# A change to a kernel

A Trainium2 kernel in raw Bass. Each change is traced through the code before it is run; then its result is given, and at the end why.

## The inputs

From the reference program:

~~~python
D_MODEL = 1024
BATCH = 1
SEQ = 512
DEPTH = 1
ATT_HEADS = 8
ATT_HEAD_DIM = 64
IDX_HEADS = 8
IDX_HEAD_DIM = 64
TOPK_MAX = 256
Q_BLOCK = 128
RET_HEADS = 4
RET_HEAD_DIM = 128
RET_CHUNK = 128
ROPE_THETA = 10000.0
ATT_WIDTH = ATT_HEADS * ATT_HEAD_DIM
RET_WIDTH = RET_HEADS * RET_HEAD_DIM
MIX_WIDTH = ATT_WIDTH + RET_WIDTH
IN_SPLITS = (ATT_WIDTH, ATT_WIDTH, ATT_WIDTH, IDX_HEADS * IDX_HEAD_DIM, IDX_HEAD_DIM, IDX_HEADS,
             RET_WIDTH, RET_WIDTH, RET_WIDTH, RET_WIDTH)
IN_WIDTH = sum(IN_SPLITS)
N_GROUPS = 4
EXPERTS_PER_GROUP = 8
N_EXPERTS = N_GROUPS * EXPERTS_PER_GROUP
EXPERT_TOPK = 2
D_EXPERT = 256
N_MOD = 6
EPS = 1e-6
kernel_name = 'hybrid_dsa_retention_hmoe_block'
_drawn_inputs = setup_inputs
def setup_inputs(seed: int = 0) -> dict:
    key = jax.random.key(seed)
    ks = jax.random.split(key, 20)
    f32 = jnp.float32
    nrm = lambda k, shape, s: jax.random.normal(k, shape, f32) * s
    L = DEPTH
    x = jax.random.normal(ks[0], (BATCH, SEQ, D_MODEL), f32)
    c = jax.random.normal(ks[1], (BATCH, D_MODEL), f32)
    positions = (jax.random.randint(ks[2], (BATCH, 1), 0, 1024) + jnp.arange(SEQ)[None, :]).astype(jnp.int32)
    return {
        'x': x,
        'c': c,
        'positions': positions,
        'g_pre_mix': 1.0 + nrm(ks[3], (L, D_MODEL), 0.05),
        'w_ada': nrm(ks[4], (L, D_MODEL, N_MOD * D_MODEL), 0.5 * D_MODEL ** -0.5),
        'b_ada': nrm(ks[5], (L, N_MOD * D_MODEL), 0.02),
        'w_in': nrm(ks[6], (L, D_MODEL, IN_WIDTH), D_MODEL ** -0.5),
        'w_out': nrm(ks[7], (L, MIX_WIDTH, D_MODEL), MIX_WIDTH ** -0.5),
        'g_post_mix': 1.0 + nrm(ks[8], (L, D_MODEL), 0.05),
        'g_pre_ffn': 1.0 + nrm(ks[9], (L, D_MODEL), 0.05),
        'w_group': nrm(ks[10], (L, D_MODEL, N_GROUPS), D_MODEL ** -0.5),
        'b_group': nrm(ks[11], (L, N_GROUPS), 0.01),
        'w_expert': nrm(ks[12], (L, D_MODEL, N_EXPERTS), D_MODEL ** -0.5),
        'b_expert': nrm(ks[13], (L, N_EXPERTS), 0.01),
        'w_gate_exp': nrm(ks[14], (L, N_EXPERTS, D_MODEL, D_EXPERT), D_MODEL ** -0.5),
        'w_up_exp': nrm(ks[15], (L, N_EXPERTS, D_MODEL, D_EXPERT), D_MODEL ** -0.5),
        'w_down_exp': nrm(ks[16], (L, N_EXPERTS, D_EXPERT, D_MODEL), D_EXPERT ** -0.5),
        'g_post_ffn': 1.0 + nrm(ks[17], (L, D_MODEL), 0.05),
    }
def setup_inputs(seed=0):
    import zlib
    import numpy as np
    out = dict(_drawn_inputs(seed))
    spreads = {}
    factors = {'b_group': 3.057, 'b_expert': 2.802, 'g_post_ffn': 3.832}
    for name, (base, spread) in spreads.items():
        noise = np.random.default_rng([zlib.crc32(name.encode()), seed]).standard_normal(out[name].shape)
        drawn = base * np.exp(spread * noise) if base else spread * noise
        out[name] = __import__('jax').numpy.asarray(drawn.astype(out[name].dtype))
    for name, factor in factors.items():
        out[name] = (out[name] * factor).astype(out[name].dtype)
    return out
~~~

## The kernel

This version passes the check below. Parts that the changes do not touch are left out, as marked.

~~~python
from contextlib import ExitStack
import math
import numpy as np
import concourse.bass as bass
from concourse import mybir
P = 128
D = 1024
S = 512
NB = S // P
KD = D // P
HEADS, DH = 8, 64
RHEADS, RDH = 4, 128
# ... lines 13 to 22 left out
MAGIC = 1.5 * 2.0 ** 23
TWO_PI = (6.28125, 0.0019350051879882812, 3.019916050268e-07)
HALF = P // 2
# ... lines 26 to 47 left out
GU_LANDED = {p: sum(64 if q in SOON else 32 for q in ORDER[:POS[p] + 1] if GU_SLOT[q] == GU_SLOT[p]) for p in ORDER}
# ... lines 49 to 52 left out
NOBODY = 8 * S
# ... lines 54 to 64 left out
I32 = mybir.dt.int32
U32 = mybir.dt.uint32
COL = {"qa": 0, "ka": 512, "va": 1024, "qi": 1536, "kw": 2048, "qr": 2120, "kr": 2632, "vr": 3144, "gr": 3656}
KW = DH + HEADS
KINDS = ["qi", "kw", "ka", "qa", "va", "qr", "kr", "vr", "gr"]
TURNED = ("qi", "kw", "ka", "qa", "qr", "kr")
def last_block(kind):
    return 0 if kind == "kw" else NB - 1
PROJECTED = [(kind, b) for kind in KINDS for b in range(last_block(kind) + 1)]
ITEMS = ([("ada", 0), ("ada", 1), ("ada", 2), ("ada", 3), ("in", "qi"), ("in", "kw"), ("ada", 4), ("in", "ka"),
          ("ada", 5), ("in", "qa"), ("ada", 6), ("in", "va"), ("ada", 7), ("in", "qr"), ("ada", 8), ("in", "kr"),
# ... lines 76 to 78 left out
ADA_BESIDE = {kind: 4 + i for i, kind in enumerate(k for k in KINDS if k != "kw")}
C_ID, C_CAUSAL, C_LT, C_ONES, C_TRIG, C_IOTA = 0, 128, 256, 384, 512, 516
# ... lines 81 to 85 left out
C_ZERO = C_EPS + 1
NCONST = C_ZERO + 1
def shape_constants():
    c = np.zeros((P, NCONST), np.float32)
    i = np.arange(P)
    c[:, C_ID:C_ID + P] = np.eye(P)
    c[:, C_CAUSAL:C_CAUSAL + P] = np.where(i[None, :] <= i[:, None], 0.0, NEG)
    c[:, C_LT:C_LT + P] = i[:, None] < i[None, :]
# ... lines 94 to 100 stand in the diff
    part, far, a, s = i // HALF, i // 32 % 2, i // 4 % 8, i % 4
    c[:, C_ROW:C_ROW + P] = 2 * (32 * far + 8 * s + a) + part + 1
    c[:, C_EPS] = EPS
    g = 1.0 - 2.0 ** (-5.0 - np.arange(RHEADS))
    diff = np.arange(S)[None, None, :] - i[:, None, None]
    decay = np.where(diff >= 0, np.exp(np.log(g)[None, :, None] * np.maximum(diff, 0)), 0.0) * RDH ** -0.5
    pair = (np.arange(NB)[None, :, None] * P + i[:, None, None]) * 2 + np.arange(2)[None, None, :]
    c[:, C_PAIR:C_PAIR + 2 * NB] = pair.reshape(P, 2 * NB) - NOBODY
    e = np.arange(NE)
    c[:, C_KEY:C_KEY + NE] = NE - 1 - e + np.where(e < FIXED, 2.0 * NE * S * (FIXED - e), 0.0)
    return c, decay.reshape(P, RHEADS * S).astype(np.float32)
IHEADS = [(b, h) for b in range(1, NB) for h in range(HEADS)]
AHEADS = [(b, h) for b in range(NB) for h in range(HEADS)]
class Plan:
    def __init__(self):
        self.bank, self.before, last = {}, {}, {}
        self.tp, self.sc, self.rope, self.unit, self.scores = {}, {}, {}, {}, 0
        self.v = {}
        def use(name, bank, width=1):
            self.bank[name] = bank
            self.before[name] = [last[b] for b in range(bank, bank + width) if b in last]
            for b in range(bank, bank + width):
# ... lines 123 to 139 left out
        idx_from, att_from, ret_from = units.index(("ka", 1)), units.index(("va", 0)), units.index(("gr", 0))
        for n, (s, b) in enumerate(units):
            name = ("unit", s, b)
            if (s, b) == ("ka", 0):
                use(("kwback",), 7)
            self.unit[name] = n
            use(name, n % 2)
            step(*name)
            if s in TURNED:
                self.rope[name] = len(self.rope)
# ... lines 150 to 178 left out
            if s in ("ka", "va", "kr") and b == NB - 1:
                m = {"ka": 2, "va": 3, "kr": 4}[s]
# ... lines 181 to 199 left out
        use(("table",), 7)
# ... lines 201 to 208 left out
def build(nc, t, out):
    plan = Plan()
    steps = plan.steps
    with ExitStack() as ctx:
        def sb(name, words, dt=F32, parts=P):
            return ctx.enter_context(nc.sbuf_tensor(name, [parts, words], dt))
        def sem(name):
            return ctx.enter_context(nc.semaphore(name))
        psum = ctx.enter_context(nc.psum_tensor("psum", [P, 8 * 512], F32))
        ps = [psum[:, i * 512:(i + 1) * 512] for i in range(8)]
        ring = sb("ring", RING * SLOT)
        xs = sb("xs", NB * D)
        hT = sb("hT", KD * S)
        work = sb("work", 4 * 2048 + 512)
        both_bufs = sb("both_bufs", 2048 + 2560)
        ropebuf, retbuf = both_bufs[:, 0:2048], both_bufs[:, 2048:4608]
        rows = sb("rows", 4 * D)
        accB, G1, S2, T2 = (rows[:, i * D:(i + 1) * D] for i in range(4))
        score = sb("score", P * (2 + 3 + 4))
        cst = sb("cst", NCONST)
# ... lines 229 to 234 left out
        ctl = sb("ctl", NOV + 1 + NE, I32)
        gix = sb("gix", 1, U32)
        six = sb("six", 1, U32)
        x3 = xs[:, :].rearrange("p (b d) -> p b d", b=NB)
        hT3 = hT[:, :].rearrange("p (k t) -> p k t", k=KD)
        ident = cst[:, C_ID:C_ID + P]
        ones = cst[:, C_ONES:C_ONES + P]
        qaT = work[:, 0:2048].rearrange("p (c t) -> p c t", c=4)
        kaT = work[:, 2048:4096].rearrange("p (c t) -> p c t", c=4)
        va = work[:, 4096:6144].rearrange("p (b e) -> p b e", b=NB)
        qiT = work[:, 6144:8192].rearrange("p (c t) -> p c t", c=4)
# ... lines 246 to 256 stand in the diff
        mixA = work[:, 6144:8192].rearrange("p (c t) -> p c t", c=4)
        Rsb = work[:, 0:2048].rearrange("p (b e) -> p b e", b=NB)
        def tail(s):
# ... lines 260 to 264 left out
        into.update(qr=qrT, kr=krT)
# ... lines 266 to 268 left out
        def gate_and_up(s):
            if s < RING:
                return ring[:, s * SLOT:s * SLOT + 2 * KD * F]
            return (rows[:, :], both_bufs[:, 0:2 * KD * F], xs[:, 0:2 * KD * F])[s - RING]
# ... lines 273 to 277 left out
        def cols(at, n):
            return sm[:, at:at + n]
# ... lines 280 to 304 left out
        x_ss, x_r, x_n = sem("x_ss"), sem("x_r"), sem("x_n")
        wout_done = sem("wout_done")
# ... lines 307 to 314 stand in the diff
        relu_ready, relu_used = sem("relu_ready"), sem("relu_used")
        mod_done, mod_ready = sem("mod_done"), sem("mod_ready")
        it_ready, kw_out = sem("it_ready"), sem("kw_out")
# ... lines 318 to 359 left out
        h2_dram = nc.dram_tensor("h2_rows", [S, D], F32, kind="Internal").ap()
        st_dram = nc.dram_tensor("norm_rows", [2, D], F32, kind="Internal").ap()
        y_dram = nc.dram_tensor("pair_rows", [2 * S, D], F32, kind="Internal").ap()
# ... lines 363 to 376 left out
        def bank(use):
            return ps[plan.bank[use]]
        def read_out(use):
# ... lines 380 to 384 left out
            if use == ("kwback",):
                return rope_ab, plan.rope[("unit", "ka", 0)] + 1
            if use in plan.rope:
                return rope_ab, plan.rope[use] + 1
            if use in plan.v:
                return v_ready, plan.v[use] + 1
            if kind == "unit":
# ... lines 392 to 400 left out
                    "rank": lambda: (early_ready, 1),
                    "wout": lambda: (mix_n, use[1] + 1)}[kind]()
# ... lines 403 to 408 stand in the diff
            if kind == "ada":
                return ada_done, what + 1
            if kind == "in":
                return unit_done, plan.unit[("unit", what, last_block(what))] + 1
            return wout_done, NB
        def rotated(kind):
            return roped, plan.rope[("unit", kind, last_block(kind))] + 1
# ... lines 416 to 423 stand in the diff
            return evac, plan.tp[use] + 1 - KD
        XG = [work[:, (4 + i) * D:(5 + i) * D] for i in range(GATHERS)]
        XT = [hT[:, (2 + i) * KD * P:(3 + i) * KD * P].rearrange("p (k c) -> p k c", k=KD) for i in range(2)]
# ... lines 427 to 431 left out
        YG = [room[:, i * 2 * D:(i + 1) * 2 * D].rearrange("p (j d) -> p j d", j=2)
              for room in (rows, both_bufs) for i in range(2)]
        BLANK = score[:, 0:D]
        SEL = [score[:, i * S:(i + 1) * S] for i in range(DIRECT)]
        SUM_BANK, SUMMED = (2, 4, 0, 6), 2
# ... lines 437 to 443 left out
        def load_half(sp, e, s, part, signal):
            w = KD * F // 2
            at = gate_and_up(s)
            for m, weights in enumerate((wg_d, wu_d)):
                sp.dma_start(at[:, (2 * m + part) * w:(2 * m + part + 1) * w],
                             pick(weights, e)[:, part * w:(part + 1) * w]).then_inc(signal, 16)
        def load_down(sp, e, s, signal):
            sp.dma_start(down_rows(s), pick(wd_d, e)).then_inc(signal, 16)
        def load_down_half(sp, e, s, part, signal):
            c = slice(part * D, (part + 1) * D)
# ... lines 454 to 459 left out
        def iT(h, j):
            at = (0, 512, 896, 1152)[j] + (h % 2) * 1280
            return retbuf[:, at:at + S - j * P]
        zero = cst[:, C_ZERO:C_ZERO + 1]
        eps = cst[:, C_EPS:C_EPS + 1]
# ... lines 465 to 472 left out
        SMX = [xs[:, i * 512:(i + 1) * 512] for i in range(2)]
        PEX = [xs[:, 1024 + i * 512:1536 + i * 512] for i in range(2)]
# ... lines 475 to 485 left out
        def rt(at, n):
            return score[:, at:at + NB * n].rearrange("p (b n) -> p b n", b=NB)
        def spare(at, n):
            return retbuf[:, 2048 + at:2048 + at + n]
        LG, GMAX, GSUBV, GEXV, GSUM, GTOP = rt(0, 36), rt(144, 1), rt(152, NG), rt(168, NG), rt(184, 1), rt(188, 1)
# ... lines 491 to 512 left out
        RANK_AT, EARLY_AT = (spare(at, NB * NEARLY).rearrange("p (b n) -> p b n", b=NB) for at in (320, 336))
# ... lines 514 to 518 left out
        def _(sp):
            sp.dma_start(cst[:, :], t["cst"]).then_inc(cst_in, 16)
            for n, (kind, what) in enumerate(ITEMS):
# ... lines 522 to 530 left out
                elif kind == "in":
                    width = KW if what == "kw" else 512
                    sp.dma_start(chunk(n, width), w_in[:, :, COL[what]:COL[what] + width]).then_inc(landed[s], 16)
                else:
                    sp.dma_start(chunk(n), w_out[:, :, what * 512:(what + 1) * 512]).then_inc(landed[s], 16)
# ... lines 536 to 542 stand in the diff
            sp.dma_start(w_router[:, :, NG:NG + NE], w_exp).then_inc(router_in, 16)
            for e in (0, 3):
                sp.wait_ge(*used_up(LAST_IN[e]))
# ... lines 546 to 556 left out
            sp.wait_ge(unit_done, len(plan.unit))
# ... lines 558 to 590 left out
            for part in range(2):
                sp.wait_ge(gu_mm if part else gu_half, 1)
                for place in SOON:
                    load_half(sp, name(place), GU_SLOT[place], part, gu_in[GU_SLOT[place]])
# ... lines 595 to 601 left out
            for part in range(2):
                for place in UNITS[HALVED]:
                    s = GU_SLOT[place]
                    sp.wait_ge(gu_mm, GU_FREED[place])
                    load_half(sp, name(place), s, part, gu_rest[0] if part else gu_in[s])
            for part in range(2):
# ... lines 608 to 619 left out
            rows = y_dram.rearrange("(b p j) d -> b p j d", b=NB, j=2)
            for b in range(NB):
                sp.dma_start(YG[b], rows[b]).then_inc(y_back[b], 16)
            sp.wait_ge(gu_mm, NS)
            sp.dma_start(x3[:, NB - 1, :], out_blocks[NB - 1]).then_inc(x_in, 16)
            for part, c in enumerate(HALVES):
                sp.wait_ge(o_add, part + 1)
# ... lines 627 to 632 left out
        def _(pe):
            def chunk_unit(name, b):
# ... lines 635 to 639 left out
                at = tokens(name)
# ... lines 641 to 653 left out
                mm.then_inc(unit_done, 1)
            def turn_weights_back():
                o = take(pe, ("kwback",))
                pe.wait_ge(kw_out, 1)
# ... lines 658 to 661 left out
            def sum_mod(i):
                m, half = i // 2, i % 2
# ... lines 664 to 684 left out
            for b in range(NB):
                if b == NB - 2:
                    sum_mod(RING - 1)
                pe.wait_ge(x_n, b + 1)
# ... lines 689 to 702 left out
            def idx(b, h):
# ... lines 704 to 706 left out
                pe.wait_ge(*rotated("kw"))
                pe.matmul(o[:, 0:n], qiT[lo:lo + DH, h // 2, b * P:(b + 1) * P], kiT[lo:lo + DH, 0:n],
                          start=True, stop=True).then_inc(sc_done, 1)
            def ret_scores(h):
                if h == 0:
                    pe.wait_ge(*rotated("kr"))
# ... lines 713 to 877 left out
            def gate_up(u):
# ... lines 879 to 885 left out
                for k in range(KD):
# ... lines 887 to 893 left out
                    for h, place in enumerate(UNITS[u]):
                        rows = slice(h * n, (h + 1) * n)
# ... lines 896 to 906 left out
            def end_last(u):
# ... lines 908 to 912 left out
                def down_half(i):
# ... lines 914 to 919 left out
                    for n in range(2):
                        o = ps[Y_BANK[(2 * u + n) % 3]]
                        for h, place in enumerate(UNITS[u]):
                            rows = slice(h * r, (h + 1) * r)
# ... lines 924 to 936 left out
            def down(u):
# ... lines 938 to 941 left out
                for n in range(2):
# ... lines 943 to 946 left out
                    for i in range(KF):
                        for h, place in enumerate(UNITS[u]):
                            rows = slice(h * r, (h + 1) * r)
# ... lines 950 to 962 left out
            def overflow(o):
                pe.wait_ge(ov_x, o * 16 + 16)
                rows = XG[0].rearrange("p (q k) -> p k q", k=KD)
                for k in range(KD):
                    mm = pe.transpose(ps[2 + k // 4][:, (k % 4) * P:(k % 4 + 1) * P], rows[:, k, :], ident)
# ... lines 968 to 1016 left out
        def _(act):
            a = nc.scalar
            act.dma_start(cc, t["c"].rearrange("a (p k) -> (a p) k", k=KD)).then_inc(c_in, 16)
            act.dma_start(posi, prow(t["positions"], S)).then_inc(pos_in, 16)
            act.dma_start(cg, pcol("g_pre_mix")).then_inc(pre_in, 16)
            act.dma_start(cb.rearrange("p (m k) -> p m k", m=2),
# ... lines 1023 to 1029 stand in the diff
            for b in range(NB):
                a.activation(xn[:, b, :], x3[:, b, :], ACT.Square, accum_out=ss1[:, b:b + 1]).then_inc(x_ss, 1)
            act.wait_ge(x_ss, NB)
            a.activation(r1, ss1, ACT.Sqrt, bias=eps, scale=1.0 / D).then_inc(rooted, 1)
            act.wait_ge(x_r, 1)
            for b in range(NB):
                a.activation(xn[:, b, :], x3[:, b, :], ACT.Identity, bias=zero, scale=ss1[:, b:b + 1]).then_inc(x_n, 1)
            def bring(use, dst):
                act.wait_ge(tp_done, plan.tp[use] + 1)
                n = dst.shape[1] if len(dst.shape) == 2 else dst.shape[1] * dst.shape[2]
                src = bank(use)[:, 0:n]
                if len(dst.shape) == 3:
                    src = src.rearrange("p (c t) -> p c t", c=dst.shape[1])
                a.activation(dst, src, ACT.Copy).then_inc(evac, 1)
            act.wait_ge(gs_ready, 2)
            for k in range(0, KD, 2):
# ... lines 1046 to 1056 stand in the diff
            act.dma_start(rb[:, NG:NG + NE], prow(t["b_expert"], NE)).then_inc(post_in, 16)
# ... lines 1058 to 1083 stand in the diff
                    act.wait_ge(sc_done, plan.sc[s] + 1)
                    if i >= 2:
                        act.wait_ge(relu_used, i - 1)
                    a.activation(RELU[i % 2][:, 0:n], bank(s)[:, 0:n], ACT.Relu).then_inc(relu_ready, 1)
                elif s[0] == "att":
# ... lines 1089 to 1094 left out
                    a.activation(PEX[u % 2][:, 0:n], SMX[u % 2][:, 0:n], ACT.Exp, bias=nmx[:, u % 2:u % 2 + 1],
                                 scale=-1.0, accum_out=rsum[:, b, h:h + 1]).then_inc(att_exp, 1)
                elif s[0] == "pt":
# ... lines 1098 to 1101 left out
                elif s[0] == "even":
                    for u in (s[1], s[1] + 1):
                        n = (AHEADS[u][0] + 1) * P
                        act.wait_ge(att_inv, u // 2 + 1)
                        a.activation(PEX[u % 2][:, 0:n], PEX[u % 2][:, 0:n], ACT.Identity, bias=zero,
                                     scale=rinv[:, u % 2:u % 2 + 1]).then_inc(att_even, 1)
                elif s[0] == "pv" and AHEADS[s[1]][1] == HEADS - 2:
                    b = AHEADS[s[1]][0]
                    act.wait_ge(o_done, s[1] + 2)
                    a.activation(mixA[:, :, b * P:(b + 1) * P],
                                 bank(("atto", b))[:, :].rearrange("p (c t) -> p c t", c=4), ACT.Copy).then_inc(att_ready, 1)
                elif s[0] == "reto":
# ... lines 1114 to 1118 left out
                    a.activation(Rsb[:, :, h * RDH:(h + 1) * RDH],
                                 bank(s)[:, :].rearrange("p (b e) -> p b e", b=NB), ACT.Copy).then_inc(R_ready, 1)
                elif s[0] == "RETN":
                    act.wait_ge(unit_done, len(plan.unit))
                    act.wait_ge(ret_ss, RHEADS)
                    a.activation(rr, ssr, ACT.Sqrt, bias=eps, scale=1.0 / RDH).then_inc(ret_sq, 1)
                    for b in range(NB):
                        bring(("rett", b), hT3[:, 4:8, b * P:(b + 1) * P])
                elif s[0] == "OUT":
                    for b in range(NB + 1):
                        if b < NB:
                            w = plan.bank[("wout", b)] * 512
# ... lines 1131 to 1133 left out
                            a.activation(rm[:, b:b + 1], ssm[:, b:b + 1], ACT.Sqrt, bias=eps,
                                         scale=1.0 / D).then_inc(rooted, 1)
# ... lines 1136 to 1140 left out
                        if b < NB:
# ... lines 1142 to 1144 left out
                            a.activation(r2[:, b:b + 1], ss2[:, b:b + 1], ACT.Sqrt, bias=eps,
                                         scale=1.0 / D).then_inc(res_sq, 1)
# ... lines 1147 to 1150 left out
            def turned(u):
                if u >= 2:
                    act.wait_ge(gu_mm, u - 1)
                for q in range(2):
                    act.wait_ge(xt_mm, 2 * u + 1 + q)
                    a.activation(XT[u % 2][:, 4 * q:4 * q + 4, :],
                                 ps[XT_BANK[q]][:, :].rearrange("p (k c) -> p k c", k=4), ACT.Copy).then_inc(xt_ev, 1)
            def gated(u):
# ... lines 1159 to 1161 left out
                a.activation(EG[u % 2], ps[GU_BANK[u % 2]][:, 0:F], ACT.Exp, scale=-1.0).then_inc(gu_exp, 1)
            def hid_turned(u):
# ... lines 1164 to 1166 left out
                a.activation(HT[u % 2].rearrange("p i c -> p (i c)"), ps[HT_BANK][:, 0:KF * P],
                             ACT.Copy).then_inc(ht_ev, 1)
            def downed(u):
# ... lines 1170 to 1174 left out
                a.activation(YO[u % 2][:, 0:512], ps[Y_BANK[(2 * u) % 3]][:, :], ACT.Identity, bias=zero,
                             scale=row_wt[:, u:u + 1]).then_inc(y_evA, 1)
# ... lines 1177 to 1180 left out
            def overflow(o):
                act.wait_ge(ov_turned, o + 1)
                for q in range(2):
                    ins = a.activation(XT[0][:, 4 * q:4 * q + 4, :],
                                       ps[2 + q][:, :].rearrange("p (k c) -> p k c", k=4), ACT.Copy)
                ins.then_inc(ov_brought, 1)
                act.wait_ge(ov_gu, o + 1)
                a.activation(EG[1], ps[4][:, 0:F], ACT.Exp, scale=-1.0).then_inc(ov_exp, 1)
                act.wait_ge(ov_ht, o + 1)
                a.activation(HT[0].rearrange("p i c -> p (i c)"), ps[HT_BANK][:, 0:KF * P], ACT.Copy).then_inc(ov_htev, 1)
                act.wait_ge(ov_y, o + 1)
                act.wait_ge(ov_ix, o * 3 + 3)
                a.activation(YO[0][:, 0:512], ps[6][:, :], ACT.Identity, bias=zero, scale=over_wt).then_inc(ov_evA, 1)
# ... lines 1194 to 1206 left out
            for i in range(KF):
                act.wait_ge(ht_mm, NU + i)
                a.activation(HT[(NU - 1) % 2][:, i, :], ps[HT_BANK][:, i * P:(i + 1) * P], ACT.Copy).then_inc(ht_ev, 1)
            downed(NU - 1)
            a.activation(yr, eps.to_broadcast([P, NB]), ACT.Sqrt, bias=eps).then_inc(root_set, 1)
            act.wait_ge(root_set, 2)
            for b in range(NB):
# ... lines 1214 to 1216 left out
                a.activation(yr[:, b:b + 1], yss[:, b:b + 1], ACT.Sqrt, bias=eps, scale=1.0 / D).then_inc(y_sq, 1)
                if b == NB - 2:
                    act.wait_ge(y_inv, b + 1)
                    a.activation(YG[b][:, 1, :], YG[b][:, 1, :], ACT.Identity, bias=zero,
                                 scale=yss[:, b:b + 1]).then_inc(y_scaled, 1)
        @block.vector
        def _(dve):
            v = nc.vector
            chained = [0]
            def link(ins):
                chained[0] += 1
                ins.then_inc(v_chain, 1)
                dve.wait_ge(v_chain, chained[0])
            def relay(ins, s, n):
                ins.then_inc(s, 1)
# ... lines 1232 to 1238 left out
            def ada(i, piece, pieces):
                m, half = i // 2, i % 2
                acc = (accA[:, m, :] if m < 2 else accB)[:, half * 512:(half + 1) * 512]
                w = chunk(AT[("ada", i)])
                if m < 2:
                    if pieces == 4 and piece == 0:
                        dve.wait_ge(quarter_in, 16)
                    else:
                        dve.wait_ge((half_in, landed)[2 * piece // pieces][AT[("ada", i)]], 16)
                elif piece == 0:
                    land(dve, AT[("ada", i)])
                if piece == 0:
                    if m >= 2 and half == 0:
                        dve.wait_ge(bias_in, 16 * (m - 1))
                for k in range(piece * KD // pieces, (piece + 1) * KD // pieces):
                    if m < 2 and k == 0:
                        ins = v.tensor_scalar(acc, w[:, 0, :], sc_[:, 0:1], None, ALU.mult)
                    else:
                        ins = v.scalar_tensor_tensor(out=acc, in0=w[:, k, :], scalar=sc_[:, k:k + 1], in1=acc,
                                                     op0=ALU.mult, op1=ALU.add)
                    if k < KD - 1:
# ... lines 1260 to 1278 stand in the diff
                    if (i, piece) == (RING - 1, 2):
                        dve.wait_ge(rooted, 1)
                        v.reciprocal(ss1, r1).then_inc(x_r, 1)
                    ada(i, piece, pieces)
            dve.wait_ge(pre_in, 32)
            dve.wait_ge(modA_done, 2)
            o = bank(("modA",))
            v.tensor_tensor(sh1, o[:, 0:KD], cb[:, 0:KD], ALU.add).then_inc(gs_ready, 1)
            link(v.tensor_tensor(modA_s[:, 0:KD], o[:, KD:2 * KD], cb[:, KD:2 * KD], ALU.add))
            relay(v.scalar_tensor_tensor(out=gs1, in0=modA_s[:, 0:KD], scalar=1.0, in1=cg, op0=ALU.add,
                                         op1=ALU.mult), gs_ready, 2)
            for k in range(1, KD, 2):
# ... lines 1291 to 1297 stand in the diff
                table = 1 if kind in ("qr", "kr") else 0
                rows = slice(0, DH if kind == "kw" else P)
# ... lines 1300 to 1318 stand in the diff
            def topk():
                for b in range(1, NB):
# ... lines 1321 to 1344 left out
            def logits(b):
                dve.wait_ge(router_done, b + 1)
                o = bank(("router", b))
                if b == 0:
                    link(v.tensor_tensor(rb[:, :], o[:, 36:72], rb[:, :], ALU.add))
                ins = v.scalar_tensor_tensor(out=LG[:, b, :], in0=o[:, 0:36], scalar=ss2[:, b:b + 1],
                                             in1=rb[:, :], op0=ALU.mult, op1=ALU.add)
                relay(ins, lg_ready, b + 1)
            def routing():
                def numbers(n):
                    return cst[:, C_IOTA:C_IOTA + n].unsqueeze(1).to_broadcast([P, NB, n])
# ... lines 1356 to 1361 left out
                v.tensor_tensor(GSUBV, LG[:, :, 0:NG], GMAX.to_broadcast([P, NB, NG]), ALU.subtract).then_inc(g_sub, 1)
# ... lines 1363 to 1377 left out
                v.tensor_tensor(DSUB, BEST[:, :, 1:2], BEST[:, :, 0:1], ALU.subtract).then_inc(d_sub, 1)
                link(v.tensor_tensor(OH1, ET, EM.to_broadcast([P, NB, NE]), ALU.is_equal))
                dve.wait_ge(oh_ready, 1)
                link(v.tensor_tensor(OH2, OH, OH1, ALU.subtract))
                dve.wait_ge(rank_done, 1)
                link(v.tensor_copy(score[:, 960:1120], bank(("rank",))[:, 0:(NB + 1) * NE]))
# ... lines 1384 to 1417 left out
                for n in range(2):
                    c = slice(n * 512, (n + 1) * 512)
                    v.tensor_tensor(G2[:, c], bank(("MOD", 5, n))[:, :], G2[:, c], ALU.mult).then_inc(mod_ready, 1)
# ... lines 1421 to 1483 left out
                def iota(n):
                    return cst[:, C_IOTA:C_IOTA + n].unsqueeze(1).to_broadcast([P, 2 * NB, n])
                link(v.tensor_tensor(IN_TILE, in_pairs(TILE, NT), iota(NT), ALU.is_equal))
                v.tensor_tensor(IN_ROW, in_pairs(ROW, P),
                                cst[:, C_ROW:C_ROW + P].unsqueeze(1).to_broadcast([P, 2 * NB, P]), ALU.is_equal)
                v.tensor_tensor(IN_WT, IN_TILE, in_pairs(wts, NT), ALU.mult)
                v.tensor_tensor(IN_TILE, IN_TILE, cst[:, C_PAIR:C_PAIR + 2 * NB].unsqueeze(2).to_broadcast(
                    [P, 2 * NB, NT]), ALU.mult).then_inc(slot_ready, 1)
                link(v.tensor_tensor(OVC, BINC.unsqueeze(1).to_broadcast([P, NOV, NE]),
                                cst[:, C_IOTA:C_IOTA + NOV].unsqueeze(2).to_broadcast([P, NOV, NE]), ALU.is_le))
# ... lines 1494 to 1498 left out
                v.tensor_copy(row_wt, bank(("table",))[:, NT:2 * NT]).then_inc(wt_ready, 1)
                link(v.tensor_scalar(pid_t[:, FIRST_UNITS:NT], bank(("table",))[:, FIRST_UNITS:NT], float(NOBODY), None,
# ... lines 1501 to 1504 left out
            for s in steps:
                if s in plan.rope:
                    rotate(s)
                elif s in plan.v:
                    pass
                elif s[0] == "unit":
                    pass
                elif s[0] == "gate":
# ... lines 1513 to 1516 left out
                    relay(v.tensor_tensor(gr[:, b, :], bank(("unit", "gr", b))[:, :], gr[:, b, :], ALU.mult), g_ready,
                          b + 1)
                elif s[0] == "idx":
# ... lines 1520 to 1529 left out
                    if h == HEADS - 1:
                        link(v.tensor_tensor(m[:, b * P:n], m[:, b * P:n], cst[:, C_CAUSAL:C_CAUSAL + P], ALU.add))
                elif s[0] == "att":
# ... lines 1533 to 1536 left out
                    if u == 0:
                        dve.wait_ge(x_n, NB)
                    if u >= 2:
                        dve.wait_ge(att_exp, u - 1)
                    v.tensor_tensor_reduce(SMX[u % 2][:, 0:n], bank(s)[:, 0:n], mask_of(b),
                                           -ATT_SCALE, 3.0e38, ALU.add, ALU.min,
                                           nmx[:, u % 2:u % 2 + 1]).then_inc(att_max, 1)
                elif s[0] == "even":
                    b, h = AHEADS[s[1]]
                    dve.wait_ge(att_exp, s[1] + 2)
                    if s[1] >= 2:
                        dve.wait_ge(att_even, s[1])
# ... lines 1549 to 1555 stand in the diff
                elif s[0] == "ret":
                    h = s[1]
                    if h == 0:
# ... lines 1559 to 1563 left out
                    for j in range(NB):
                        n = S - j * P
                        dve.wait_ge(sc_done, plan.sc[("ret", h, j)] + 1)
                        v.tensor_tensor(iT(h, j), bank(("ret", h, j))[:, 0:n], decay[:, h, 0:n],
                                        ALU.mult).then_inc(it_ready, 1)
                elif s[0] == "reto":
                    h = s[1]
                    if h == 0:
                        dve.wait_ge(roped, len(plan.rope))
                    dve.wait_ge(R_ready, h + 1)
                    R = Rsb[:, :, h * RDH:(h + 1) * RDH]
                    sq = ropebuf[:, 0:NB * RDH].rearrange("p (b e) -> p b e", b=NB)
                    link(v.tensor_tensor(sq, R, R, ALU.mult))
                    relay(v.tensor_reduce(ssr[:, h * NB:(h + 1) * NB], sq, AX, ALU.add), ret_ss, h + 1)
                    if h == 2:
                        for g in range(3):
                            Rg = Rsb[:, 0:NB - 1, g * RDH:(g + 1) * RDH]
                            ins = v.tensor_tensor(Rg, Rg, gr[:, 0:NB - 1, g * RDH:(g + 1) * RDH], ALU.mult)
                        link(ins)
                    elif h == 3:
# ... lines 1584 to 1586 left out
                elif s[0] == "RETN":
# ... lines 1588 to 1594 left out
                elif s[0] == "MOD":
# ... lines 1596 to 1601 left out
                    for n in range(2):
                        c = slice(n * 512, (n + 1) * 512)
                        o = bank(("MOD", m, n))
                        if m == 2:
                            ins = v.tensor_tensor(G1[:, c], o, G1[:, c], ALU.mult)
                        elif m == 3:
                            ins = v.tensor_copy(T2[:, c], o)
                        elif m == 4:
                            ins = v.scalar_tensor_tensor(out=S2[:, c], in0=o, scalar=1.0, in1=S2[:, c], op0=ALU.add,
                                                         op1=ALU.mult)
                        ins.then_inc(mod_ready, 1)
                elif s[0] == "OUT":
                    shift_router()
                    for b in range(NB):
                        w = plan.bank[("wout", b)] * 512
# ... lines 1617 to 1635 left out
                        v.tensor_tensor(H2[b % 2], H2[b % 2], T2, ALU.add).then_inc(h2_ready, 1)
# ... lines 1637 to 1669 left out
            def select():
                dve.wait_ge(blank_out, 16 * DIRECT)
                link(v.tensor_copy(tok_f, tok_t[:, NS:NU]))
                for i in range(DIRECT):
                    for b in range(NB):
                        ins = v.tensor_scalar(SEL[i][:, b * P:(b + 1) * P], cst[:, C_IOTA:C_IOTA + P], float(b * P),
                                              tok_f[:, i:i + 1], ALU.add, ALU.is_equal)
                ins.then_inc(sel_ready, 1)
# ... lines 1678 to 1705 left out
            def combine(b):
                y = YG[b]
                dve.wait_ge(sel_done, b + 1)
                at = SUM_BANK[b] * 512
                relay(v.tensor_tensor(y[:, 0, :], y[:, 0, :], psum[:, at:at + D], ALU.add), y_sum, b + 1)
# ... lines 1711 to 1716 left out
            def scale(b):
# ... lines 1718 to 1725 left out
            scale(0)
# ... lines 1727 to 1729 left out
            scale(1)
# ... lines 1731 to 1740 left out
        def _(pool):
            g = nc.gpsimd
            def rotate(s):
# ... lines 1744 to 1752 stand in the diff
            g.memset(accB, 0.0).then_inc(accB_clear, 1)
            bias(2)
            for s in steps:
                if s in plan.rope:
                    rotate(s)
                if s[0] == "MOD" and s[1] < 5:
                    bias(s[1] + 1)
            pool.wait_ge(mod_ready, 6)
            pool.dma_start(st_dram[0:1, :], S2[0:1, :]).then_inc(st_out, 16)
            pool.dma_start(st_dram[1:2, :], T2[0:1, :]).then_inc(st_out, 16)
# ... lines 1763 to 1770 left out
            token_bound, pair_bound = g.to_reg(S - 1), g.to_reg(2 * S - 1)
# ... lines 1772 to 1832 left out
def kernel(**inputs):
# ... lines 1834 to 1836 left out
    cst, decay = shape_constants()
    given = {name: np.ascontiguousarray(inputs[name]) for name in INPUTS}
    given.update(cst=cst, decay=decay)
# ... lines 1840 to 1847 left out
~~~

## The check

Each version is built for the chip and then run in the instruction-level simulator with its race detector on. The run must end, and the outputs must be finite and agree with the reference within bounds. A version can fail by a data race, a semaphore race, a deadlock, NaN or inf, wrong values, a read of memory that it has not written, or a refusal by the build. The simulator fills memory that was never written with NaN and refuses most reads of bytes that still belong to an earlier tile.

## Change 1, to the kernel above

~~~diff
--- before.py
+++ after.py
@@ -94,7 +94,7 @@
     c[:, C_ONES:C_ONES + P] = 1.0
     for n, half in enumerate((DH // 2, RDH // 2)):
         c[:, C_TRIG + 2 * n] = np.float32(10000.0) ** (-(i % half).astype(np.float32) / np.float32(half))
-        c[:, C_TRIG + 2 * n + 1] = np.where(i // half % 2 == 0, 1.0, -1.0)
+        c[:, C_TRIG + 2 * n + 1] = np.where(i // half % 2 == 0, -1.0, 1.0)
     c[:, C_IOTA:C_IOTA + P + 1] = np.arange(P + 1)
     p = np.arange(NEARLY)
     c[:, C_FIX:C_FIX + NEARLY] = P * (p // 2) + p % 2 + 1
@@ -246,11 +246,10 @@
         kiT = work[:, 8192:8704]
         head_wts = retbuf[DH:KW, 0:S]
         into = {"qi": qiT, "ka": kaT, "qa": qaT}
-        trig = xs[:, 2048:4096].rearrange("p (n f t) -> p n f t", n=2, f=2)
-        posi = ropebuf[:, 0:S].bitcast(I32)
-        posf, turns = xs[:, 0:S], xs[:, S:2 * S]
-        CROSS = [ropebuf[:, i * S:(i + 1) * S] for i in range(2)]
+        trig = [home.rearrange("p (f t) -> p f t", f=2) for home in (ropebuf[:, 0:2 * S], xs[:, 2048:2048 + 2 * S])]
         SWAPPED = [ropebuf[:, (2 + i) * S:(3 + i) * S] for i in range(2)]
+        posi = SWAPPED[0].bitcast(I32)
+        posf, turns = T2[:, 0:S], T2[:, S:2 * S]
         decay = xs[:, 2048:4096].rearrange("p (h t) -> p h t", h=RHEADS)
         xn = work[:, 0:4096].rearrange("p (b d) -> p b d", b=NB)
         accA = work[:, 4096:6144].rearrange("p (m n) -> p m n", m=2)
@@ -307,8 +306,8 @@
         ang_ready, trig_ready = sem("ang_ready"), sem("trig_ready")
         modA_done, gs_ready = sem("modA_done"), sem("gs_ready")
         unit_done, tp_done, sc_done, o_done = sem("unit_done"), sem("tp_done"), sem("sc_done"), sem("o_done")
-        rope_ab, roped, swapped, pos_in = (sem("rope_ab"), sem("roped"), [sem("swapped0"), sem("swapped1")],
-                                                       sem("pos_in"))
+        rope_ab, roped, swapped, crossed, pos_in = (sem("rope_ab"), sem("roped"), sem("swapped"), sem("crossed"),
+                                                    sem("pos_in"))
         evac = sem("evac")
         v_ready = sem("v_ready")
         g_exp, g_ready = sem("g_exp"), sem("g_ready")
@@ -403,6 +402,8 @@
         def take(pe, use):
             for earlier in plan.before[use]:
                 pe.wait_ge(*read_out(earlier))
+                if earlier in plan.rope:
+                    pe.wait_ge(swapped, plan.rope[earlier] + 1)
             return ps[plan.bank[use]]
         def used_up(item):
             kind, what = item
@@ -416,8 +417,6 @@
         def pieces(kind):
             half = (RDH if kind in ("qr", "kr") else DH) // 2
             return [slice(at, at + half) for at in range(0, P, half)]
-        def swaps_to(r):
-            return sum(16 * len(pieces(u[1])) for u, n in plan.rope.items() if n <= r and n % 2 == r % 2)
         def tokens(kind):
             return slice(P if kind == "qi" else 0, S)
         def brought(use):
@@ -536,7 +535,7 @@
                 if (kind, what) == ("ada", 2):
                     sp.dma_start(x3, t["x"].rearrange("a (b p) d -> (a p) b d", p=P)).then_inc(x_in, 16)
                 if (kind, what) == ("in", "gr"):
-                    sp.wait_ge(rope_ab, len(plan.rope))
+                    sp.wait_ge(roped, len(plan.rope))
                     sp.dma_start(xs[:, 2048:4096], t["decay"]).then_inc(decay_in, 16)
             sp.wait_ge(sc_done, plan.sc[("idx",) + IHEADS[-1]] + 1)
             sp.dma_start(w_router[:, :, 0:NG], w_grp).then_inc(router_in, 16)
@@ -1023,7 +1022,13 @@
                           b_ada[0:2, :].rearrange("m (p k) -> p m k", k=KD)).then_inc(pre_in, 16)
             act.wait_ge(c_in, 16)
             a.activation(ctmp[:, 0:8], cc, ACT.Exp, scale=-1.0).then_inc(c_exp, 1)
+            def sines(n):
+                act.wait_ge(ang_ready, n + 1)
+                a.activation(trig[n][:, 1, :], trig[n][:, 1, :], ACT.Sin, bias=zero,
+                             scale=cst[:, C_TRIG + 2 * n + 1:C_TRIG + 2 * n + 2]).then_inc(trig_ready, 1)
+                a.activation(trig[n][:, 0, :], trig[n][:, 0, :], ACT.Sin).then_inc(trig_ready, 1)
             act.wait_ge(cst_in, 16)
+            sines(0)
             a.activation(r1, eps.to_broadcast([P, NB]), ACT.Sqrt, bias=eps).then_inc(root_set, 1)
             act.wait_ge(root_set, 1)
             act.wait_ge(x_in, 16)
@@ -1046,11 +1051,6 @@
                 act.wait_ge(tp_done, k + 1)
                 a.activation(hT3[:, k, :], bank(("x", k))[:, :], ACT.Identity, bias=sh1[:, k:k + 1],
                              scale=gs1[:, k:k + 1]).then_inc(x_evA, 1)
-            for n in range(2):
-                act.wait_ge(ang_ready, n + 1)
-                a.activation(trig[:, n, 1, :], trig[:, n, 1, :], ACT.Sin, bias=zero,
-                             scale=cst[:, C_TRIG + 2 * n + 1:C_TRIG + 2 * n + 2]).then_inc(trig_ready, 1)
-                a.activation(trig[:, n, 0, :], trig[:, n, 0, :], ACT.Sin).then_inc(trig_ready, 1)
             act.dma_start(G1, prow(t["g_post_mix"], D)).then_inc(post_in, 16)
             act.dma_start(S2, prow(t["g_pre_ffn"], D)).then_inc(post_in, 16)
             act.dma_start(rb[:, 0:NG], prow(t["b_group"], NG)).then_inc(post_in, 16)
@@ -1058,26 +1058,28 @@
             def swap(s):
                 kind = s[1]
                 r, at = plan.rope[s], tokens(kind)
-                act.wait_ge(rope_ab, r + 1)
+                act.wait_ge(unit_done, plan.unit[s] + 1)
+                if kind == "kw":
+                    a.activation(head_wts, bank(s)[DH:KW, :], ACT.Copy).then_inc(kw_out, 1)
                 if r >= 2:
                     act.wait_ge(roped, r - 1)
                 rows = pieces(kind)
                 for n, here in enumerate(rows):
                     there = rows[(n ^ 1) % 2] if kind == "kw" else rows[n ^ 1]
-                    act.dma_start(SWAPPED[r % 2][here, at], CROSS[r % 2][there, at]).then_inc(swapped[r % 2], 16)
+                    ins = a.activation(SWAPPED[r % 2][here, at], bank(s)[there, at], ACT.Copy)
+                ins.then_inc(swapped, 1)
             for s in steps:
                 if s in plan.v:
                     name, b = s[1:]
                     act.wait_ge(unit_done, plan.unit[s] + 1)
                     a.activation((vr if name == "vr" else va)[:, b, :], bank(s)[:, :], ACT.Copy).then_inc(v_ready, 1)
-                elif s == ("unit", "kw", 0):
-                    act.wait_ge(unit_done, plan.unit[s] + 1)
-                    a.activation(head_wts, bank(s)[DH:KW, :], ACT.Copy).then_inc(kw_out, 1)
+                elif s in plan.rope:
+                    swap(s)
                 elif s[0] == "unit" and s[1] == "gr":
                     act.wait_ge(unit_done, plan.unit[s] + 1)
                     a.activation(gr[:, s[2], :], bank(s)[:, :], ACT.Exp, scale=-1.0).then_inc(g_exp, 1)
-                elif s[0] == "sums" and s[1] in TURNED:
-                    swap(("unit",) + s[1:])
+                elif s == ("sums", "ka", 0):
+                    sines(1)
                 elif s[0] == "idx":
                     b, h = s[1:]
                     i, n = IHEADS.index((b, h)), (b + 1) * P
@@ -1260,19 +1262,19 @@
                         link(ins)
                 if piece == pieces - 1:
                     ins.then_inc(ada_done, 1)
-            def angles():
-                dve.wait_ge(pos_in, 16)
-                link(v.tensor_copy(posf, posi))
-                for n in range(2):
-                    cos, sin = trig[:, n, 0, :], trig[:, n, 1, :]
-                    link(v.tensor_scalar(sin, posf, cst[:, C_TRIG + 2 * n:C_TRIG + 2 * n + 1], None, ALU.mult))
-                    link(v.tensor_scalar(turns, sin, 1.0 / (2 * math.pi), MAGIC, ALU.mult, ALU.add))
-                    link(v.tensor_scalar(turns, turns, MAGIC, None, ALU.subtract))
-                    for part in TWO_PI:
-                        link(v.scalar_tensor_tensor(out=sin, in0=turns, scalar=-part, in1=sin, op0=ALU.mult, op1=ALU.add))
-                    link(v.tensor_scalar(sin, sin, 3.1415925, -3.1415925, ALU.min, ALU.max))
-                    link(v.scalar_tensor_tensor(out=cos, in0=sin, scalar=-1.0, in1=sin, op0=ALU.mult, op1=ALU.min))
-                    v.tensor_scalar(cos, cos, math.pi / 2, None, ALU.add).then_inc(ang_ready, 1)
+            def angles(n):
+                cos, sin = trig[n][:, 0, :], trig[n][:, 1, :]
+                link(v.tensor_scalar(sin, posf, cst[:, C_TRIG + 2 * n:C_TRIG + 2 * n + 1], None, ALU.mult))
+                link(v.tensor_scalar(turns, sin, 1.0 / (2 * math.pi), MAGIC, ALU.mult, ALU.add))
+                link(v.tensor_scalar(turns, turns, MAGIC, None, ALU.subtract))
+                for part in TWO_PI:
+                    link(v.scalar_tensor_tensor(out=sin, in0=turns, scalar=-part, in1=sin, op0=ALU.mult, op1=ALU.add))
+                link(v.tensor_scalar(sin, sin, 3.1415925, -3.1415925, ALU.min, ALU.max))
+                link(v.scalar_tensor_tensor(out=cos, in0=sin, scalar=-1.0, in1=sin, op0=ALU.mult, op1=ALU.min))
+                v.tensor_scalar(cos, cos, math.pi / 2, None, ALU.add).then_inc(ang_ready, 1)
+            dve.wait_ge(pos_in, 16)
+            link(v.tensor_copy(posf, posi))
+            angles(0)
             for i in range(RING):
                 pieces = 4 if i == RING - 1 else 2
                 for piece in range(pieces):
@@ -1291,7 +1293,6 @@
                 dve.wait_ge(tp_done, k + 1)
                 v.tensor_scalar(hT3[:, k, :], bank(("x", k))[:, :], gs1[:, k:k + 1], sh1[:, k:k + 1], ALU.mult,
                                 ALU.add).then_inc(x_evV, 1)
-            angles()
             def rotate(s):
                 kind, g = s[1:]
                 r, at = plan.rope[s], tokens(kind)
@@ -1300,19 +1301,15 @@
                 dst = kiT if kind == "kw" else into[kind][:, g, :]
                 dve.wait_ge(unit_done, plan.unit[s] + 1)
                 dve.wait_ge(trig_ready, 2 * table + 2)
-                if r >= 2:
-                    dve.wait_ge(roped, r - 1)
-                if kind == "kw":
-                    dve.wait_ge(kw_out, 1)
                 if (kind, g) == ("ka", 0):
                     dve.wait_ge(kw_turned, 1)
                     back = bank(("kwback",))[:, 0:NB * HEADS].rearrange("p (b h) -> p b h", b=NB)
                     link(v.tensor_scalar(wi, back, IDX_SCALE, None, ALU.mult))
                 o = bank(s)[rows, at]
-                v.tensor_tensor(dst[rows, at], o, trig[rows, table, 0, at], ALU.mult)
+                ins = v.tensor_tensor(dst[rows, at], o, trig[table][rows, 0, at], ALU.mult)
                 if kind == "kw":
-                    v.tensor_tensor(dst[DH:2 * DH, :], o, trig[rows, table, 0, :], ALU.mult)
-                v.tensor_tensor(CROSS[r % 2][rows, at], o, trig[rows, table, 1, at], ALU.mult).then_inc(rope_ab, 1)
+                    ins = v.tensor_tensor(dst[DH:2 * DH, :], o, trig[table][rows, 0, :], ALU.mult)
+                ins.then_inc(rope_ab, 1)
             def mask_of(b):
                 at = (None, 0, 256, 640)[b]
                 return cst[:, C_CAUSAL:C_CAUSAL + P] if b == 0 else score[:, at:at + (b + 1) * P]
@@ -1549,7 +1546,10 @@
                     v.reciprocal(rinv, rsum[:, b, h:h + 2]).then_inc(att_inv, 1)
                 elif s[0] == "sums":
                     kind, b = s[1:]
-                    if kind != "kw" and b < NB - 1:
+                    if kind == "kw":
+                        dve.wait_ge(x_n, NB)
+                        angles(1)
+                    elif b < NB - 1:
                         ada(ADA_BESIDE[kind], b, NB - 1)
                 elif s[0] == "keys":
                     select_keys({"qa": 4, "va": 4, "qr": 2, "kr": 2}.get(s[1], 0))
@@ -1744,9 +1744,14 @@
                 kind, b = s[1:]
                 r, at = plan.rope[s], tokens(kind)
                 dst = (kiT if kind == "kw" else into[kind][:, b, :])[:, at]
+                other = SWAPPED[r % 2][:, at]
+                table = 1 if kind in ("qr", "kr") else 0
+                pool.wait_ge(trig_ready, 2 * table + 2)
+                pool.wait_ge(swapped, r + 1)
+                g.tensor_tensor(other, other, trig[table][:, 1, at], ALU.mult).then_inc(crossed, 1)
+                pool.wait_ge(crossed, r + 1)
                 pool.wait_ge(rope_ab, r + 1)
-                pool.wait_ge(swapped[r % 2], swaps_to(r))
-                g.tensor_tensor(dst, dst, SWAPPED[r % 2][:, at], ALU.add).then_inc(roped, 1)
+                g.tensor_tensor(dst, dst, other, ALU.add).then_inc(roped, 1)
             def bias(m):
                 pool.wait_ge(accB_clear, m - 1)
                 pool.dma_start(accB[0:1, :], b_ada[m:m + 1, :]).then_inc(bias_in, 16)
~~~

### Trace

1. Hunks in order.
 - `c[:, C_TRIG + 2 * n + 1]`: the sine sign flips per half.
 - `trig` becomes two homes: `ropebuf[:, 0:1024]` and `xs[:, 2048:3072]`. `CROSS` goes, `posi` lies on `SWAPPED[0]` (ropebuf 1024:1536), and `posf` and `turns` lie in `T2`.
 - `swapped` becomes one semaphore and `crossed` is new.
 - `take` adds a wait on `swapped`, and `swaps_to` goes.
 - The decay load waits on `roped`.
 - `sines(0)` moves to the start of ACT, and `sines(1)` to `("sums","ka",0)`.
 - `swap` turns from DMAs into ACT copies out of PSUM, with `head_wts` inside it.
 - `angles(n)` splits: 0 at the start of DVE, 1 at the `kw` sums.
 - DVE `rotate` loses `roped`, `kw_out` and the cross product.
 - Pool `rotate` gains a multiply.

2. Sign and swap. The old form gave dst[here] += x[there]·sin[there], with + for the lower half as source. For here = 0:32, there = 32:64, that is −sin·x. The new form multiplies after the swap by the entry at `here`, which is −1 for the lower half. The frequency depends on `i % half`, equal on both rows. For `kw`, `rows[(n ^ 1) % 2]` gives sources 1, 0, 1, 0, so rows 64:128 repeat rows 0:64, and the sign repeats with period 64. For `qr`, half is 64, giving two pieces with signs − and +. The values agree.

3. SWAPPED slots. Does a copy overwrite a slot still in use? r = 0 and r = 1 go free. At r = 2 ACT waits `roped` ≥ 1, which is Pool's last read of slot 0. At the last r it waits for r − 2 in the same way. Pool waits `swapped` ≥ r + 1, multiplies, waits `crossed` ≥ r + 1, waits `rope_ab` ≥ r + 1, then adds. Each semaphore has one incrementing engine. The in-place product is ordered by `crossed`, as the Trainium skill's GPSIMD Engine Reference would want for any dependence between Pool instructions. Pool's operands are all SBUF, and `swapped` counts the last of ACT's strictly ordered copies. These slots hold.

4. Bank reuse. For an earlier rope unit, `take` waits both `rope_ab` and `swapped` at its index + 1. For `kw`, the `head_wts` copy stands before the swap copies on ACT, so `swapped` covers it too. `("kwback",)` is not in `plan.rope` and keeps its own wait. The PE's next write is ordered after both readers.

5. Are the two readers ordered against each other? ACT: `act.wait_ge(unit_done, plan.unit[s] + 1)`, then copies from `bank(s)`. DVE: `dve.wait_ge(unit_done, plan.unit[s] + 1)`, then `v.tensor_tensor(dst[rows, at], o, trig[table][rows, 0, at], ALU.mult)` from the same bank. For `qi`, block 0, both read columns 128:512 of all quadrants. Neither waits for the other: `trig_ready` is met long before, and `roped` concerns r − 2. The former code ran ACT only on `kw`, with `dve.wait_ge(kw_out, 1)` between. The Trainium skill's PSUM page says two engines on one bank × quadrant at once collide, ScalarE read against VectorE read included. This is a bank conflict that nothing prevents. Whether the detector reports reads against reads is not shown.

6. `trig[1]` in xs. `angles(1)` writes it after `dve.wait_ge(x_n, NB)`, whose increments follow ACT's last read of `x3`. The decay DMA into xs 2048:4096 waits for all of `roped`. Each `roped` follows Pool's sine read and, through `rope_ab`, DVE's cosine read. Closed.

7. `trig[0]`, `posi`, `posf`. `posi` is read by DVE at the start. ACT's first write to `SWAPPED[0]` needs `unit_done`, which rests on DVE's later `hT3` writes. `sq` in ropebuf 0:512 waits `roped` for every unit. `posf` and `turns` take T2 0:1024. The printed G1 and S2 loads and the accB DMAs miss T2, and its next visible writer is MOD 3.

8. Deadlock. ACT at `("sums","ka",0)` waits `ang_ready` ≥ 2, produced at DVE's `kw` sums. Both walk the same `steps`, and `kw` precedes `ka` in the units. The step-list construction is partly left out, but the printed unit order gives no cycle. DVE's `qr` wait for `trig_ready` ≥ 4 comes later. At the start, ACT waits `ang_ready` ≥ 1 and DVE needs nothing from `sines(0)` before then.

9. Moved read of `cst`. The new DVE start is `dve.wait_ge(pos_in, 16)`, `link(v.tensor_copy(posf, posi))`, `angles(0)`. Its first `tensor_scalar` reads `cst[:, C_TRIG:C_TRIG + 1]`. Those bytes come from SP's `sp.dma_start(cst[:, :], t["cst"]).then_inc(cst_in, 16)`. Formerly `angles()` stood after waits on `rooted` and `tp_done`, and `rooted` follows ACT's `act.wait_ge(cst_in, 16)`, so the order was inherited. Now what supplies it? `pos_in` counts only the positions DMA, issued from ACT. `c_exp`, if DVE waits on it earlier, is incremented by the Exp above ACT's `cst_in` wait, so it carries nothing about cst. The Trainium skill's DMA page states that nothing orders DMAs but a completion semaphore. No printed DVE line waits `cst_in`. Lines 1232 to 1238 are left out and could hold one, though no earlier DVE work printed needs it.

10. Correction of scope for step 9. ACT's `sines(0)` comes after its own `cst_in` wait, so only DVE's read is exposed. The later `angles(1)` has `rooted` behind it.

11. Weighing. Arithmetic, slots, buffer homes and semaphore counts hold. Two accesses stand without order. The first met is DVE's read of `cst` against the constants' DMA, unordered on every schedule unless an unseen line waits. The second is the ACT and DVE reads of one PSUM bank in each rope unit. Both belong to the race class. A late constants load could show as unwritten data instead, but an unordered pair is the likelier first report. The forecast is a data race, with doubt from the left-out lines and from how read pairs are treated.

Verdict before the run: it fails with a data race (chance of passing: 36 in 100).

### Result

The version failed with a data race.

~~~text
PsumBankConflict: PSUM bank conflict (core 0): DVE READ(psum) and the earlier Activation READ(psum) both use PSUM bank 0, partitions 0-31, and nothing orders them: the earlier instruction is Activation instruction #27 and engine DVE is only synchronized with Activation instructions through #21.
Prior Instruction I-2825 : ACT Activation out=[dt.float32@both_bufs_set+148608:[[4608, 32], [1, 384]]] in=[dt.float32@psum_set+128:[[4096, 32], [1, 384]], 0, 1, 0] func=ActivationFunctionType.Copy 
Current Instruction I-3781 : DVE TensorTensor wait:S[trig_ready]>=2 out=[dt.float32@work_set+6272:[[8704, 128], [1, 384]]] in=[dt.float32@psum_set+128:[[4096, 128], [1, 384]], dt.float32@both_bufs_set+128:[[4608, 128], [1, 384]]] op=AluOpType.mult  update:S[rope_ab]++1
~~~

## Trying a fix

Step 5 found this: it names two unordered readers of one bank in each rotated unit. Bank 0, columns 128:512 is `qi` block 0: Activation's Copy writes `SWAPPED[0][32:64, 128:512]` (148608 = 32·4608 + 1152), and DVE's cosine product writes `qiT`. DVE must wait for `swapped` at r + 1, which counts ACT's last copy, before reading.

~~~diff
--- before.py
+++ after.py
@@ -1302,4 +1302,5 @@
                 dve.wait_ge(unit_done, plan.unit[s] + 1)
                 dve.wait_ge(trig_ready, 2 * table + 2)
+                dve.wait_ge(swapped, r + 1)
                 if (kind, g) == ("ka", 0):
                     dve.wait_ge(kw_turned, 1)
~~~

The wait puts DVE's bank reads after all of ACT's copies in every rotated unit, `kw` with its `head_wts` copy included. ACT's `swap` needs only `unit_done` and `roped` of unit r - 2, both independent of this DVE step, so no printed cycle arises. The constants read of step 9 was evidently passed without a report. A reuse of `ropebuf` or `T2` in left-out lines, or a step-order deadlock, could still show. Chance of passing: 80 in 100.

The patched version passed the check.

The run confirms that ordering the two readers removes the conflict; it passed in the simulator and was not run on a chip. The patch cures the fault and gives up the overlap of the two reads. The cause's "DVE must wait for `swapped`" is too strict: ACT could wait on `rope_ab` instead. The waits on `unit_done` in DVE's `rotate` and on `swapped` in `take` are now implied by other waits.

## Why change 1 failed

The deciding rule is the PSUM page's, which step 5 cites: two engines may not touch one bank × quadrant at once, reads included. Before the change DVE alone made both products of a rotated unit, and only `kw` had a second reader, ordered by `kw_out`. On a chip the harm comes whenever the reads overlap: the page measured `PSUM_COLLISION` and wrong data for ScalarE-read with VectorE-read.

The trace in hindsight. Step 5 traced the reported pair and the lost `kw_out` order, but step 11 ranked it second. Its "The first met is DVE's read of `cst`" is false: the first reported is the pair of reads. Its "Two accesses stand without order" is not borne out: the patched version keeps `angles(0)` at the start of DVE and passes, so a left-out line likely orders the `cst` read. Step 9 said that lines were left out, yet the verdict leaned on their silence, as does step 10's "only DVE's read is exposed". Step 3 overstates the GPSIMD page with "any dependence": the page asks for a wait where a Pool instruction reads partitions that a different core wrote in the preceding one. The result also closes step 5's doubt whether read pairs are reported: they are. Steps 7 and 8 leaned partly on left-out lines.

To carry over. When a change lets two different engines touch the same PSUM bank × 32-partition quadrant, as by moving a copy onto ACT while DVE still reads there, check that one access is ordered after the other's completion, directly or through other waits; a shared wait on the matmul does not order two reads.
